# A change to a kernel

A Trainium2 kernel in Tile. Each change is traced through the code before it is run; then its result is given, and at the end why.

## The inputs

From the reference program:

~~~python
D_MODEL = 1024
BATCH = 1
SEQ = 1024
DEPTH = 2
GRID_W = 64
CTX_LEN = 256
D_MIX = D_MODEL
N_GROUPS = 4
GROUP_W = D_MIX // N_GROUPS
NA_HEADS = 4
NA_HEAD_DIM = GROUP_W // NA_HEADS
NA_WIN_R_MAX = 8
NA_WIN_C = 16
POOL_WINDOWS = (2, 4, 8, 16)
POOL_CH = GROUP_W // len(POOL_WINDOWS)
FNO_GROUPS = 4
FNO_CH = GROUP_W // FNO_GROUPS
MLA_HEADS = 4
MLA_NOPE = 64
MLA_ROPE = 32
MLA_V = GROUP_W // MLA_HEADS
MLA_Q_RANK = 256
MLA_KV_RANK = 128
ROPE_BASE = 10000.0
Q_BLOCK = 128
PROJ_SIZES = (GROUP_W, GROUP_W, GROUP_W, GROUP_W, GROUP_W, MLA_Q_RANK, MLA_KV_RANK, MLA_ROPE)
D_IN = 5 * GROUP_W + MLA_Q_RANK + MLA_KV_RANK + MLA_ROPE
N_EXPERTS = 16
EC_CAPACITY_FACTOR = 2
D_EXPERT = 1024
EPS = 1e-6
kernel_name = 'hybrid_diffusion_parallel_head_groups'
~~~

The reference program's inputs, by name, type and shape:

~~~text
x: float32 [1, 1024, 1024]
c: float32 [1, 1024]
ctx: float32 [1, 256, 1024]
c_ctx: float32 [1024]
ada_w: float32 [2, 1024, 6144]
ada_b: float32 [2, 6144]
norm1_g: float32 [2, 1024]
norm2_g: float32 [2, 1024]
w_in: float32 [2, 1024, 1696]
na_bias: float32 [2, 4, 15, 31]
pool_w: float32 [2, 4, 64, 64]
pool_scale: float32 [2, 256]
fno_w: float32 [2, 256, 256]
mla_q_norm: float32 [2, 256]
mla_w_uq: float32 [2, 256, 384]
mla_kv_norm: float32 [2, 128]
mla_w_uk: float32 [2, 128, 256]
mla_w_uv: float32 [2, 128, 256]
grp_norm: float32 [2, 4, 256]
w_out: float32 [2, 1024, 1024]
router_w: float32 [2, 1024, 16]
exp_w_gate: float32 [2, 16, 1024, 1024]
exp_w_up: float32 [2, 16, 1024, 1024]
exp_w_down: float32 [2, 16, 1024, 1024]
final_norm: float32 [1024]
~~~

## The kernel

This version passes the check below. Parts that the changes do not touch are left out, as marked.

~~~python
import itertools
import numpy as np
import concourse.bass as bass
import concourse.tile as tile
from concourse import mybir
from concourse.masks import make_identity
F32 = mybir.dt.float32
F32R = mybir.dt.float32r
I32 = mybir.dt.int32
BF16 = mybir.dt.bfloat16
AF = mybir.ActivationFunctionType
ALU = mybir.AluOpType
# ... lines 13 to 15 left out
D = 1024
# ... lines 17 to 19 left out
KT = 8
H = 4
NE = 16
# ... lines 23 to 26 left out
WIN_C = 16
NEG = -1e30
AHEAD, BEHIND = (4, 12), (3, 4)
GROUPS = (0, 2), (2, 2), (4, 4), (8, 2)
NWP, NHP = 6, 31
SMALL = (16, 28), (64, 6), (256, 8), (512, 6)
# ... lines 33 to 37 left out
def f32(ap):
    return ap.bitcast(F32)
class Line:
    def __init__(self):
        self.now, self.todo = 0, []
    def add(self, gen, delay):
        self.todo.append([self.now + delay, gen])
    def run(self, due):
        for w in [w for w in self.todo if w[0] <= due]:
            d = next(w[1], self)
            if d is self:
# ... lines 49 to 53 left out
        self.run(self.now)
    def drain(self):
        while self.todo:
            self.tick()
class Kernel:
    def __init__(self, nc, tc, a, dbg=None):
        self.nc, self.tc, self.a, self.dbg = nc, tc, a, dbg or {}
        self.pending, self.delays = [[], []], ()
    def wpage(self, shape, dt=F32, name="wp"):
        return self.sb.tile(shape, dt, name=name, tag="wp", bufs=NWP)
    def half(self, shape, dt=F32, name="hp"):
        return self.sb.tile(shape, dt, name=name, tag="hp", bufs=NHP)
    def small(self, shape, dt=F32, name="sm"):
        n = int(np.prod(shape[1:])) // (2 if dt == BF16 else 1)
        size, bufs = next((z, b) for z, b in SMALL if n <= z)
        return self.sb.tile(shape, dt, name=name, tag=f"s{size}", bufs=bufs)
    def b1(self, shape, name="b1"):
        return self.ps.tile(shape, F32, name=name, tag="b1", bufs=8 - NM)
    def m1(self, shape, name="m1"):
        return self.ps.tile(shape, F32, name=name, tag="m1", bufs=NM)
# ... lines 74 to 80 stand in the diff
    def mm(self, out, l, r, start, stop):
        self.nc.tensor.matmul(out, l, r, start=start, stop=stop)
    def mm3(self, out, lh, ll, rh, rl, start, stop):
        self.mm(out, lh, rh, start, False)
        self.mm(out, lh, rl, False, False)
        self.mm(out, ll, rh, False, stop)
    def tr(self, out, src):
        p = src.shape[0]
        self.nc.tensor.transpose(out, src, self.ident[:p, :p])
    def rstd(self, *args):
        for _ in self.rstd_steps(*args):
            pass
    def rstd_steps(self, out, ss, n, width, pool=False):
        nc = self.nc
        v = self.small([128, 16], name="rs_v")[:, :n]
        nc.vector.tensor_scalar(v, ss, 1.0 / width, EPS, op0=ALU.mult, op1=ALU.add)
        r = self.small([128, 16], name="rs_r")[:, :n]
        if pool:
            nc.gpsimd.tensor_tensor(r, v, self.mhalf[:, :n], ALU.pow)
# ... lines 100 to 105 left out
        nc.vector.tensor_tensor(t, r, r, ALU.mult)
        nc.vector.tensor_tensor(t, t, v, ALU.mult)
        nc.vector.tensor_scalar(t, t, -0.5, 1.5, op0=ALU.mult, op1=ALU.add)
        nc.vector.tensor_tensor(out, r, t, ALU.mult)
    def sumsq(self, out, src, width):
        scr = self.scr
        self.nc.scalar.activation(scr[:, :width], src, AF.Square, accum_out=out)
    def brow(self, out, row, width):
        self.nc.sync.dma_start(out, bass.AP(tensor=row.tensor, offset=row.offset, ap=[[0, 128], [1, width]]))
    def setup(self):
# ... lines 116 to 122 left out
        nc.vector.tensor_tensor(self.ident2, self.ident[:, :64], self.ident[:, 64:], ALU.add)
# ... lines 124 to 129 left out
        self.cc = cs.tile([128, KT, 32], F32, name="cc")
        nc.vector.memset(self.cc, 0.0)
        o = DEPTH * V_ROWS
        for r in range(2):
            nc.scalar.activation(self.cc[:, :, r], self.vec[:, o + 8 * r:o + 8 * r + 8], AF.Silu)
    def tables(self):
# ... lines 136 to 142 left out
        self.aff = self.cst.tile([128, NT + NTC, NE], F32, name="aff")
        self.take = self.cst.tile([128, NT + NTC, NE, 5], BF16, name="take")
        rh, rl = [self.small([128, NT + NTC], BF16, name="rowp") for _ in range(2)]
        nc = self.nc
        nc.vector.tensor_copy(rh, rows)
        nc.vector.tensor_tensor(rl, rows, rh, ALU.subtract)
        for j, r in enumerate((rh, rl)):
            nc.vector.tensor_copy(self.take[:, :, :, j], r[:, :, None].to_broadcast([128, NT + NTC, NE]))
# ... lines 151 to 154 left out
        self.before = self.cst.tile([128, 128], BF16, name="before")
        self.nc.vector.tensor_scalar(self.before, self.slots, rows[:, :1], float(-BIG), op0=ALU.subtract, op1=ALU.is_gt)
    def ada(self, i, r, ahead=0):
        nc, a = self.nc, self.a
        p, w = None, {}
        for s in range(KT + ahead):
            if s < KT:
                w[s] = [self.half([128, 1024], name="ada_w") for _ in range(2)]
# ... lines 163 to 165 left out
            k = s - ahead
            if k >= 0:
                if k == 0:
                    p = self.b1([128, 512], name="ada_p")
                for j in range(4):
                    nc.tensor.matmul(p[32 * j:32 * j + 32, :], self.cc[:, k, :],
                                     w[k][j // 2][:, (j % 2) * 512:(j % 2 + 1) * 512],
                                     start=(k == 0), stop=(k == KT - 1), tile_position=(0, 32 * j))
            if s < KT + ahead - 1:
# ... lines 175 to 178 left out
        nc.vector.tensor_tensor(m, p, b, ALU.add)
# ... lines 180 to 185 left out
    def mod_feature(self, i, m):
# ... lines 187 to 194 left out
        for c in range(2):
            nc.vector.tensor_scalar(f[:, c, 1], f[:, c, 1], 1.0, None, op0=ALU.add)
            nc.vector.tensor_tensor(f[:, c, 1], f[:, c, 1], g, ALU.mult)
# ... lines 198 to 207 left out
    def take_x(self, t):
        if t in self.early:
            return self.early.pop(t)
        if t not in self.xs:
            return self.load_x(t)
        nc, x = self.nc, self.xs.pop(t)
        place, yh, yl = self.extra
        for n in range(2):
# ... lines 216 to 219 left out
            nc.vector.tensor_tensor(x[:, s], p, x[:, s], ALU.add)
        return x
    def normed(self, t0, n):
# ... lines 223 to 230 left out
        for t in range(n):
            self.nc.vector.tensor_scalar(xn[t], xn[t], r[:, t:t + 1], None, op0=ALU.mult)
        return xn
    def normed_T(self, xn, k):
        p = self.b1([128, 512], name="xT")[:, :len(xn) * 128]
        for q, x in enumerate(xn):
            self.tr(p[:, q * 128:(q + 1) * 128], x[:, k * 128:(k + 1) * 128])
        return p
    def norm1_start(self):
        n = GROUPS[0][1]
        xn = self.normed(0, n)
        o = [self.half([128, 2, 128 * n], name="xnT") for _ in range(4)]
        for k in range(KT):
# ... lines 244 to 249 left out
    def norm1(self, i, side, start, then):
        nc = self.nc
        f = self.modf[i]
        self.hT = [[self.half([128, 1024], F32R, name=f"hT{k}") for k in range(KT)],
                   [self.wpage([128, 2, 1024], F32R, name=f"hTl{k}") for k in range(4)]]
        self.hTc = [self.wpage([128, 8, 256], F32R, name=f"hTc{j}") for j in range(2)]
        for t0, n in GROUPS:
            c = int(t0 >= NT)
            if t0 == 0 and start:
                src = lambda k: start[k // 2][:, k % 2]
            else:
                src = lambda k, xn=self.normed(t0, n): self.normed_T(xn, k)
            for k in range(KT):
                p = src(k)
# ... lines 264 to 267 left out
                nc.vector.tensor_tensor(lo, y, f32(hi), ALU.subtract)
            if t0 == 0:
                then()
            else:
                next(side, None)
# ... lines 273 to 278 left out
    def proj_latent(self, i):
# ... lines 280 to 282 left out
        def load():
            for k in range(0, KT, 2):
                raw = self.half([128, 2, 416], name="wD")
                nc.sync.dma_start(raw, a["w_in"][i, k * 128:k * 128 + 256, C_QC:C_QC + 416].rearrange(
# ... lines 287 to 289 left out
                self.split(hi, lo, raw)
                w.append((hi, lo))
        def tile(t):
            p = self.m1([128, 416], name="pD")
            for k in range(KT):
                hi, lo = w[k // 2]
                self.mm3(p, self.h(0, k, t * 128, 128), self.h(1, k, t * 128, 128), hi[:, k % 2], lo[:, k % 2],
                         k == 0, k == KT - 1)
# ... lines 298 to 303 left out
    def proj_va(self, i):
# ... lines 305 to 307 left out
        def load():
            for k in range(0, KT, 4):
                raw = self.half([128, 4, 256], name="wr")
                nc.sync.dma_start(raw, self.a["w_in"][i, k * 128:k * 128 + 512, C_VA:C_VA + 256].rearrange(
# ... lines 312 to 314 left out
                self.split(hi, lo, raw)
                w.append((hi, lo))
        def pair(t0):
            self.vA.append(self.half([128, 2, H, 2, 64], F32R, name="vA"))
            for t in (t0, t0 + 1):
                p = self.m1([128, 256], name="pV")
                for k in range(KT):
                    hi, lo = w[k // 4]
                    self.mm3(p, self.h(0, k, t * 128, 128), self.h(1, k, t * 128, 128), hi[:, k % 4], lo[:, k % 4],
                             k == 0, k == KT - 1)
                v = self.vA[-1][:, t % 2]
                self.split(v[:, :, 0], v[:, :, 1], p.rearrange("p (h d) -> p h d", h=H))
        return [(load if t == 0 else None, lambda t=t: pair(t)) for t in range(0, NT + NTC, 2)]
    def proj_feat(self, i, c0, put, putc):
        nc = self.nc
        w = {}
        def load(m):
            raw = self.half([128, 8, 128], name="fr")
            nc.sync.dma_start(raw, self.a["w_in"][i, :, c0 + m * 128:c0 + (m + 1) * 128].rearrange(
# ... lines 334 to 336 left out
            self.split(hi, lo, raw)
            w[m] = hi, lo
        def compute(m):
            hi, lo = w[m]
            p = [self.m1([128, 512], name="pF") for _ in range(2)]
            for k in range(KT):
                for n in range(2):
                    self.mm3(p[n], hi[:, k], lo[:, k], self.h(0, k, n * 512, 512), self.h(1, k, n * 512, 512),
                             k == 0, k == KT - 1)
            for n in range(2):
                put(m, n * 512, p[n])
            if putc is not None:
                p = self.m1([128, 256], name="pFc")
                for k in range(KT):
                    self.mm3(p, hi[:, k], lo[:, k], self.hTc[0][:, k], self.hTc[1][:, k], k == 0, k == KT - 1)
                putc(m, 0, p)
        return [(lambda m=m: load(m), lambda m=m: compute(m)) for m in range(2)]
    def put_q(self, tiles, alloc):
        def put(m, t0, p):
            for h in (2 * m, 2 * m + 1):
# ... lines 357 to 361 left out
                self.nc.vector.scalar_tensor_tensor(q[o], p[r], 0.125, f32(q[r]), op0=ALU.mult, op1=ALU.subtract)
        return put
    def put_k(self, tiles, alloc):
        nc = self.nc
        def put(m, t0, p):
            for h in (2 * m, 2 * m + 1):
# ... lines 368 to 372 left out
                nc.vector.tensor_tensor(lo[r], p[r], f32(hi[r]), ALU.subtract)
# ... lines 374 to 376 left out
    def pool_buf(self, n):
        alloc = self.half if n == L else self.small
        u = alloc([128, n + 16], name="pu")
# ... lines 380 to 382 left out
    def pool_weights(self, i):
# ... lines 384 to 391 left out
        nc.gpsimd.tensor_tensor(w, w, sc.rearrange("p (m f) -> p m f", m=2), ALU.mult)
# ... lines 393 to 426 left out
    def fno_weights(self, i):
# ... lines 428 to 432 left out
        raw = self.half([128, 2, 512], name="fwr")
# ... lines 434 to 438 left out
        hi = self.half([128, 2, 512], F32R, name="fwh")
        lo = self.half([128, 2, 512], F32R, name="fwl")
        self.split(hi, lo, raw)
        return raw, hi, lo
    def fourier(self, i, fl, out):
        nc, a = self.nc, self.a
        raw, wh, wl = self.fw
# ... lines 446 to 516 left out
    def fourier_ctx(self, i, fl, out):
        nc, a = self.nc, self.a
        raw, wh, wl = self.fw
# ... lines 520 to 551 left out
        for _ in self.pt_steps(*args):
# ... lines 553 to 582 left out
        self.nc.vector.tensor_reduce(rs, sums, axis=AX.X, op=ALU.add)
# ... lines 584 to 666 left out
    def bias_tables(self, i, h):
        nc, a = self.nc, self.a
        raw = self.half([128, 16, 64], name="tabr")
        nc.gpsimd.memset(raw, 0.0)
        pad = a["na_pad"]
        src = bass.AP(tensor=pad.tensor, offset=pad.offset + (i * H + h) * 15 * 128, ap=[[1, 64], [128, 15], [1, 64]])
        nc.sync.dma_start(raw[0:64, 0:15], src)
        nc.sync.dma_start(raw[64:128, 1:16], src)
        for _ in range(4):
# ... lines 676 to 785 left out
    def mla_prep(self, i, ctx_q):
        nc, a = self.nc, self.a
        vo = i * V_ROWS
        raw = self.half([128, 2, 384], name="uq")
# ... lines 790 to 793 left out
        raw = self.half([128, 512], name="ukv")
# ... lines 795 to 801 left out
        for t0 in range(0, NT + NTC, 2):
            c = t0 == NT
            do_q = ctx_q or not c
            src, kr = self.tokD[t0 // 2]
            src = [src[:, t] for t in range(2)]
            if not c:
                self.rope(kr.rearrange("p t (h d) -> p t h d", h=1), 1, t0, 2)
            rows = [self.half([128, 1024], name="qkvr") for _ in range(2)]
            ss = self.small([128, 2, 2], name="ssD")
            for t in range(2):
                if do_q:
                    self.sumsq(ss[:, 0, t:t + 1], src[t][:, :256], 256)
                self.sumsq(ss[:, 1, t:t + 1], src[t][:, 256:], 128)
# ... lines 815 to 818 left out
            for t in range(2):
                if do_q:
                    nc.vector.tensor_scalar(src[t][:, :256], src[t][:, :256], rs[:, 0, t:t + 1], None, op0=ALU.mult)
                nc.vector.tensor_scalar(src[t][:, 256:], src[t][:, 256:], rs[:, 1, t:t + 1], None, op0=ALU.mult)
            lq = self.half([128, 2, 2, 256], F32R, name="lTq") if do_q else None
            lk = self.small([128, 2, 256], F32R, name="lTkv")
            for kk in range(0 if do_q else 2, 3):
                p = self.b1([128, 256], name="lT")
                for t in range(2):
                    self.tr(p[:, t * 128:(t + 1) * 128], src[t][:, kk * 128:(kk + 1) * 128])
                o = vo + (V_QN + kk if kk < 2 else V_KN)
                hi, lo = (lq[:, 0, kk], lq[:, 1, kk]) if kk < 2 else (lk[:, 0], lk[:, 1])
                self.split(hi, lo, p, self.vec[:, o:o + 1])
            for t in range(2):
                cs = slice(t * 128, (t + 1) * 128)
                row = rows[t]
                if do_q:
                    p = self.b1([128, 384], name="qp")
                    for kk in range(2):
                        self.mm3(p, lq[:, 0, kk, cs], lq[:, 1, kk, cs], wqh[:, kk], wql[:, kk], kk == 0, kk == 1)
# ... lines 839 to 850 left out
    def head_T(self, hi, lo, src, c0, scale=None):
        n = src.shape[1]
        p = self.b1([128, 512], name="hT4")
        for t in range(n):
            self.tr(p[:96, t * 128:(t + 1) * 128], src[:, t, c0:c0 + 96])
        self.split(hi[:96], lo[:96], p[:96, :n * 128], scale)
# ... lines 857 to 866 left out
    def heads(self, h):
        self.qT[h] = [self.half([128, 1024], F32R, name=f"qT{h}") for _ in range(2)]
        self.kT[h] = [self.half([128, 1024], F32R, name=f"kT{h}") for _ in range(2)]
        q, k = self.pair
        for j in range(2):
            cols = slice(512 * j, 512 * j + 512)
            for dst, src, scale in ((self.kT[h], k[j], None), (self.qT[h], q[j], MLA_SCALE)):
                self.head_T(dst[0][:, cols], dst[1][:, cols], src, 96 * (h % 2), scale)
                yield
    def prep_d(self, i, ctx_q):
# ... lines 877 to 892 left out
        yield from self.heads(0)
        self.vD = [self.half([128, 2, H, 2, 64], F32R, name=f"vD{j}") for j in range(5)]
        hd = lambda x: x.rearrange("p t (h d) -> p t h d", h=H)
        for j in (4, 0, 1, 2, 3):
            v = self.small([128, 2, 256], name="vr")
            nc.sync.dma_start(v, self.rows(2 * j, 2, 768, 1024))
            for t in range(2):
                s = hd(v)[:, t]
                self.split(self.vD[j][:, t, :, 0], self.vD[j][:, t, :, 1], s, lo_on=nc.gpsimd)
# ... lines 902 to 908 left out
    def units_d(self, i, out):
        nc, k = self.nc, self
        class Unit:
            delays = (0, 1)
            def __init__(u, h, g, q, first):
                u.h, u.g, u.q = h, g, q
                u.first = first or u
            def scores(u):
# ... lines 917 to 922 left out
                for j, (n, rh, rl) in enumerate([(512, kh[:96, c:c + 512], kl[:96, c:c + 512]) for c in (0, 512)]
# ... lines 924 to 926 left out
                    nc.vector.tensor_reduce(mx[:, j:j + 1], u.S[j], axis=AX.X, op=ALU.max)
# ... lines 928 to 930 left out
                nc.vector.tensor_reduce(u.nm, mx, axis=AX.X, op=ALU.max, negate=True)
                yield
            def exps(u):
                if u.q == 0:
                    u.sums = k.small([128, 2, 3], name="smA")
                sm = u.first.sums[:, u.q]
                u.P = k.half([128, 1024], name="PA")
                u.Pc = k.small([128, 256], name="Pc")
                for j, P in enumerate((u.P[:, :512], u.P[:, 512:], u.Pc)):
                    nc.scalar.activation(P, u.S[j], AF.Exp, bias=u.nm, accum_out=sm[:, j:j + 1])
                    yield
            def turn(u):
                if u.q == 0:
                    u.pth, u.ptl = k.wpage([128, 8, 256], F32R, name="pth"), k.wpage([128, 8, 256], F32R, name="ptl")
                    u.pch = k.small([128, 2, 256], F32R, name="pch")
                    u.pcl = k.small([128, 2, 256], F32R, name="pcl")
                f = u.first
                qq = slice(u.q * 128, (u.q + 1) * 128)
                yield from k.pt_steps(f.pth[:, :, qq], f.ptl[:, :, qq], u.P, 8)
                yield from k.pt_steps(f.pch[:, :, qq], f.pcl[:, :, qq], u.Pc, 2)
# ... lines 951 to 972 left out
    def load_wout(self, i, ahead=1):
        self.wo = []
        raw = {}
        for s in range(KT + ahead):
            if s < KT:
                raw[s] = self.half([128, 1024], name="wor")
                self.nc.sync.dma_start(raw[s], self.a["w_out"][i, s * 128:(s + 1) * 128, :])
            k = s - ahead
            if k >= 0:
                hi = self.half([128, 1024], F32R, name="woh")
                lo = self.half([128, 1024], F32R, name="wol")
                self.split(hi, lo, raw.pop(k), lo_on=self.nc.gpsimd)
                self.wo.append((hi, lo))
            yield
    def prep(self, i, P, d=None):
        nc = self.nc
        ct = self.wpage([128, 2, 1024], name="ct")
        w = 768 if d else 1024
        nc.sync.dma_start(ct[:, :, :w], self.cat[2 * P * 128:(2 * P + 2) * 128, :w].rearrange("(t p) f -> p t f", p=128))
        if d:
            for _ in range(4):
# ... lines 994 to 997 left out
        src = [[ct[:, t, g * 256:(g + 1) * 256] for g in range(4)] for t in range(2)]
        for t in range(2):
            for g in range(w // 256):
                self.sumsq(ss[:, t, g:g + 1], src[t][g], 256)
                yield
        if d:
            o = next(iter(d.values()))
            for t in range(2):
                src[t][3] = o[:, t]
                self.sumsq(ss[:, t, 3:], src[t][3], 256)
# ... lines 1008 to 1010 left out
        for _ in self.rstd_steps(rs.rearrange("p a b -> p (a b)"), ss.rearrange("p a b -> p (a b)"), 8, 256, True):
            yield 4
        for t in range(2):
            for g in range(4):
                v = ct[:, t, g * 256:(g + 1) * 256]
                if d:
                    nc.vector.tensor_scalar(v, src[t][g], rs[:, t, g:g + 1], None, op0=ALU.mult)
# ... lines 1018 to 1023 left out
        hi, lo = [[self.half([128, 4, 256], F32R, name="cT") for _ in range(2)] for _ in range(2)]
# ... lines 1025 to 1028 left out
        for k in range(-1, KT // 2 + 1):
            if k + 1 < KT // 2:
# ... lines 1031 to 1034 left out
            for q in range(2 * k, 2 * k + 2) if 0 <= k < KT // 2 else ():
                nc.scalar.activation(hi[q // 4][:, q % 4], p[k][:, q % 2], AF.Copy, scale=gain(q))
            for q in range(2 * k - 2, 2 * k) if k >= 1 else ():
                nc.vector.scalar_tensor_tensor(lo[q // 4][:, q % 4], p[k - 1][:, q % 2], gain(q), f32(hi[q // 4][:, q % 4]),
                                               op0=ALU.mult, op1=ALU.subtract)
            yield
        self.cT[P] = hi, lo
        for t in range(2):
            x = self.wpage([128, 2, 1024], name="xm")
            nc.sync.dma_start(x[:, 0], self.tile_of(self.xin, 2 * P + t))
            self.xm[2 * P + t] = x
    def vectors(self, i, c):
# ... lines 1047 to 1055 left out
        nc.vector.scalar_tensor_tensor(a2, a2, 1.0, g2, op0=ALU.add, op1=ALU.mult)
        yield
    def merge(self, i, with_ctx):
        nc, a = self.nc, self.a
        self.slot = self.small([128, NT, NE], name="slot")
        self.slot_c = self.small([128, NTC, NE], name="slotc") if with_ctx else None
        rw = self.small([128, KT, 32], name="rw")
        nc.gpsimd.memset(rw, 0.0)
        nc.sync.dma_start(rw[:, :, :16], a["router_w"][i].rearrange("(k p) e -> p k e", p=128))
        def mix(t, h2T):
            p = [self.m1([128, 512], name="mixp") for _ in range(2)]
# ... lines 1067 to 1069 left out
            for m in range(2):
                ws = slice(m * 512, (m + 1) * 512)
                for k in range(KT):
                    self.mm3(p[m], ch[k // 4][:, k % 4, c], cl[k // 4][:, k % 4, c], self.wo[k][0][:, ws], self.wo[k][1][:, ws],
                             k == 0, k == KT - 1)
                    line.tick()
                line.add(residual(t, p, m, ss, h2T), 1)
        def residual(t, p, m, ss, h2T):
# ... lines 1078 to 1080 left out
            nc.vector.tensor_tensor(mg[:, s], p[m], gt1[:, s], ALU.mult)
            nc.vector.tensor_tensor(x[:, s], x[:, s], mg[:, s], ALU.add)
# ... lines 1083 to 1089 left out
            nc.vector.tensor_tensor(s2, ss[:, :1], ss[:, 1:], ALU.add)
            for _ in self.rstd_steps(r2, s2, 1, 1024, True):
# ... lines 1092 to 1099 left out
                nc.scalar.activation(h2T[:, 4 * j:4 * j + 4, q], tp[j], AF.Copy)
            for j in range(2):
                s = slice(j * 512, (j + 1) * 512)
                nc.vector.scalar_tensor_tensor(mg[:, s], x[:, s], r2, a2[:, s], op0=ALU.mult, op1=ALU.mult)
                late = t >= 2 * n - 2
                (nc.vector if late else nc.gpsimd).tensor_tensor(mg[:, s], mg[:, s], b2[:, s], ALU.add)
                yield 2 if late or not j else 3
            nc.sync.dma_start(self.tile_of(self.hrow, t), mg)
            turn(0)
            yield
            put(0)
            yield
            turn(1)
            yield
            put(1)
            yield
            if t % 2:
                yield from self.router(rw, h2T, t - 1)
                yield
# ... lines 1119 to 1125 stand in the diff
        with self.tc.manual_schedule(engines={E.PE, E.DVE, E.Activation}):
            for P in range(n):
                if P + 1 < n:
                    line.add(self.prep(i, P + 1), 0)
                    if P + 1 == 4:
                        line.run(line.now)
                        line.add(self.vectors(i, 1), 0)
                        line.run(line.now)
                h2T = self.wpage([128, 8, 256], name="h2T")
                for t in (2 * P, 2 * P + 1):
                    mix(t, h2T)
        if i + 1 < DEPTH:
            line.add((2 for _ in self.ada(i + 1, 0, ahead=2)), 0)
        line.drain()
    def router(self, rw, h2T, t0):
        nc = self.nc
        p = self.b1([128, 256], name="lg")
        for k in range(KT):
            s = 32 * (k % 4)
            nc.tensor.matmul(p[s:s + 32], rw[:, k], h2T[:, k], start=(k < 4), stop=(k >= 4), tile_position=(0, s))
# ... lines 1146 to 1154 left out
        nc.vector.tensor_reduce(mx, lg, axis=AX.X, op=ALU.max)
        e = self.small([128, 2, 16], name="lex")
        nc.vector.tensor_tensor(e, lg, mx[:, :, None].to_broadcast([128, 2, 16]), ALU.subtract)
# ... lines 1158 to 1160 left out
        nc.vector.tensor_reduce(mx, e, axis=AX.X, op=ALU.add)
        nc.vector.reciprocal(mx, mx)
        aff = self.aff[:, t0:t0 + 2]
        nc.vector.tensor_tensor(aff, e, mx[:, :, None].to_broadcast([128, 2, 16]), ALU.mult)
# ... lines 1165 to 1167 left out
        nc.gpsimd.tensor_tensor(rest, aff, g[0], ALU.subtract)
        nc.gpsimd.tensor_copy(g[1], rest)
        nc.gpsimd.tensor_tensor(g[2], rest, g[1], ALU.subtract)
    def lists(self, t0, n, cap):
        nc = self.nc
        full = cap == 128
        w = 64 if full else 128
        r, c = 16 * n * 128 // w, min(w, cap)
        p = self.b1([128, w], name="afT")[:r]
        for j in range(r // 32):
            u, h = j % (n // 2), j // (n // 2)
            nc.tensor.matmul(p[32 * j:32 * j + 32], self.aff[:, t0 + 2 * u:t0 + 2 * u + 2].rearrange("p t e -> p (t e)"),
                             self.ident[:, w * h:w * h + w], start=True, stop=True, tile_position=(0, 32 * j))
        cur, spare = [self.small([128, w], name="tks")[:r] for _ in range(2)]
        nc.vector.tensor_copy(cur, p)
        vals = self.small([128, c], name="tkv")[:r]
        for q in range(c // 8):
            s = slice(8 * q, 8 * q + 8)
            nc.vector.max(out=vals[:, s], in_=cur)
            if q + 1 < c // 8:
                nc.vector.match_replace(out=spare, in_to_replace=vals[:, s], in_values=cur, imm_value=-1.0)
            cur, spare = spare, cur
            yield
        if full:
            vals = yield from self.join(vals[:r // 2], vals, True)
        return vals
# ... lines 1194 to 1198 left out
    def join(self, x, y, full=False):
# ... lines 1200 to 1205 left out
        m, o = [self.small([128, 128], name="tkm")[:n, :2 * w if full else w] for _ in range(2)]
# ... lines 1207 to 1210 left out
        while d:
# ... lines 1212 to 1218 left out
    def best_four(self):
        self.best = None
        v = yield from self.lists(0, 4, CAP)
        v = yield from self.join(v[:32], v)
        self.best = yield from self.join(v[:16], v)
    def best_six(self):
        v = yield from self.lists(4, 2, CAP)
        v = yield from self.join(v[:16], v)
        while self.best is None:
            yield
        v = yield from self.join(self.best, v)
        self.best = v, v
    def best_all(self):
        v = yield from self.lists(6, 2, CAP)
        v = yield from self.join(v[:16], v)
        while type(self.best) is not tuple:
            yield
        yield from self.assign(0, NT, self.best[0], v, CAP)
        self.first = self.columns(0)
    def best_ctx(self):
        v = yield from self.lists(NT, NTC, CAPC)
        yield from self.assign(NT, NTC, v[:16], self.second(v), CAPC)
    def assign(self, t0, nt, x, y, cap):
# ... lines 1242 to 1245 left out
        nc.vector.tensor_reduce(least, m, axis=AX.X, op=ALU.min)
        d = self.small([16, 16], name="chd")
        nc.vector.tensor_scalar(d, self.ident[:16, :16], least, None, op0=ALU.mult)
# ... lines 1249 to 1257 left out
        with nc.allow_low_precision("counts up to 8"):
            nc.vector.tensor_reduce(above[:, 0], x[:, :, :16].rearrange("p t e -> p e t"), axis=AX.X, op=ALU.add)
# ... lines 1260 to 1267 left out
        nc.vector.scalar_tensor_tensor(v, pos, float(-BIG), x[:, :nt], op0=ALU.add, op1=ALU.mult)
        slot = self.slot_c if t0 else self.slot
        nc.vector.tensor_tensor(slot, v[:, :, :16], v[:, :, 16:], ALU.add)
        yield
    def columns(self, e, ctx=False):
        nc = self.nc
        t0, nt = (NT, NTC) if ctx else (0, NT)
        s = (self.slot_c if ctx else self.slot)[:, :, e:e + 1]
        hot = self.small([128, nt, 128], BF16, name="hot")
        if ctx:
            nc.vector.tensor_tensor(hot.rearrange("p t (j c) -> p t j c", c=32),
                                    s[:, :, :, None].to_broadcast([128, nt, 4, 32]),
                                    self.slots[:, None, None, :32].to_broadcast([128, nt, 4, 32]), ALU.is_equal)
        else:
            nc.vector.tensor_tensor(hot, s.to_broadcast([128, nt, 128]), self.slots[:, None, :].to_broadcast([128, nt, 128]),
                                    ALU.is_equal)
        p = self.b1([128, 5], name="tkp")
        for t in range(nt):
            self.mm(p, hot[:, t], self.take[:, t0 + t, e], t == 0, t == nt - 1)
        ii = self.small([128, 1], I32, name="tkii")
        if ctx:
            row = self.small([128, 1], name="tkfc")
            nc.vector.tensor_reduce(row, p[:, :2], axis=AX.X, op=ALU.add)
            nc.vector.tensor_tensor(ii, row, self.quarter, ALU.add)
        else:
            with nc.allow_low_precision("a row's number"):
                nc.vector.tensor_reduce(ii, p[:, :2], axis=AX.X, op=ALU.add)
            if e == NE - 1:
                self.place_of = self.small([128, 1], name="tkfc")
                nc.vector.tensor_copy(self.place_of, ii)
        g = self.small([128, 1], name="tkg")
        nc.vector.tensor_reduce(g, p[:, 2:], axis=AX.X, op=ALU.add)
        return ii, g
    def moe(self, i, with_ctx):
        nc, a = self.nc, self.a
        last = i == DEPTH - 1
        def weights():
            order = []
            for e in range(NE + 1):
                if e < NE:
# ... lines 1308 to 1321 stand in the diff
            nc.gpsimd.indirect_dma_start(out=xg, out_offset=None, in_=self.hrow[0],
                                         in_offset=bass.IndirectOffsetOnAxis(ap=idl, axis=0))
            return xg
        stream = weights()
# ... lines 1326 to 1356 stand in the diff
            for k in range(KT):
                hi, lo, raw = ready.pop(0)
                late.append((k, raw))
                for n in range(2):
# ... lines 1361 to 1408 stand in the diff
                    s = slice(n * 512, (n + 1) * 512)
                    self.split(yh[:, s], yl[:, s], y[:, s])
                self.extra = place, yh, yl
# ... lines 1412 to 1422 stand in the diff
                q = self.small([128, 256], name="gt2q")
                row = self.mods[i][1, 5 * D:6 * D]
                nc.sync.dma_start(q, bass.AP(tensor=row.tensor, offset=row.offset, ap=[[256, 4], [0, 32], [1, 256]]))
# ... lines 1426 to 1434 stand in the diff
            prep_x(cur)
        for e in range(NE):
            nxt = gather(e + 1) if e + 1 < NE else None
            if e == NE - 3:
                rows = self.half([128, 1024], name="iota")
                self.brow(rows, a["k_iota"][0], 1024)
# ... lines 1441 to 1446 stand in the diff
                gt2, gt2q = gates()
            if prev is not None:
                down(e - 1, prev)
            prep_h(cur)
            prev, cur = cur, nxt
        ready += stream
        if not last:
            self.latent = self.proj_latent(i + 1)
            self.latent[0][0]()
# ... lines 1456 to 1466 stand in the diff
        nc, a = self.nc, self.a
        fn = self.half([128, 1024], name="fn")
        self.brow(fn, a["final_norm"], 1024)
        tiles = {}
        for t0 in range(0, NT + 2, 2):
            if t0 < NT:
                ss = self.small([128, 2], name="ss1")
                tiles[t0] = ss, [self.take_x(t0 + t) for t in range(2)]
                for t in range(2):
                    self.sumsq(ss[:, t:t + 1], tiles[t0][1][t], 1024)
            if t0:
                ss, xs = tiles.pop(t0 - 2)
                r = self.small([128, 2], name="rs1")
                self.rstd(r, ss, 2, 1024, True)
                for t, x in enumerate(xs):
                    if t == 0:
                        nc.vector.scalar_tensor_tensor(x, x, r[:, :1], fn, op0=ALU.mult, op1=ALU.mult)
                    else:
                        nc.scalar.activation(x, x, AF.Copy, scale=r[:, 1:])
                        nc.gpsimd.tensor_tensor(x, x, fn, ALU.mult)
# ... lines 1487 to 1490 left out
    def layer(self, i, stop=None):
# ... lines 1492 to 1494 left out
        self.xacc, self.hrow = [[self.dr.tile([n, D], F32, name=f"{nm}{i}{n}") for n in ((L,) if last else (L, LC))]
                                for nm in ("xacc", "hrow")]
        self.cat = self.dr.tile([rows, D], F32, name=f"cat{i}")
# ... lines 1498 to 1504 left out
        def keep_heads(g, t0, n, one=False):
            o = {}
            per = 8 if one else min(n, 4)
            def put(h, t):
                j = t // per
                if j not in o:
                    o[j] = (self.wpage if one else self.half if n > 2 else self.small)([128, per, 256], name="oh")
# ... lines 1512 to 1521 left out
        if i == 0:
            start = self.norm1_start()
            ada = self.ada(0, 0)
            next(ada)
            chunks[0][0]()
            for _ in ada:
                pass
# ... lines 1529 to 1531 left out
        ada = (x for r in (1, 2) for x in self.ada(i, r, ahead=2))
        self.norm1(i, ada, start, lambda: None)
        cp = nc.scalar.activation
        fl, pu, puc = {}, {}, {}
# ... lines 1536 to 1540 left out
        def put_pl(m, t0, p):
            if t0 == 0:
                pu[m] = self.pool_buf(L)
            cp(pu[m][:, 8 + t0:8 + t0 + 512], p, AF.Copy)
# ... lines 1545 to 1565 left out
        def four():
            self.fw = self.fno_weights(i)
            yield
            yield from self.fourier(i, fl, keep(2, 0))
# ... lines 1570 to 1572 left out
        def pool():
            pw = self.pool_weights(i)
            yield
            yield from self.pool_mix(pw, [pu[0], pu[1]], L, keep(1, 0))
            if not last:
                yield from self.pool_mix(pw, [puc[0], puc[1]], LC, keep(1, NT))
# ... lines 1579 to 1581 left out
        for n, (_, compute) in enumerate(chunks):
# ... lines 1583 to 1585 left out
            next(ada, None)
            if n in side:
                next(side[n], None)
        for g in (ada, mla, fo, po):
            for _ in g:
                pass
        self.qA, self.kA, self.kAc = qa, ka, kac
        self.mixers(i, last, keep_heads, qac)
        for g, nm in enumerate("abcd"):
# ... lines 1595 to 1606 left out
    def mixers(self, i, last, keep_heads, qc):
        self.tabs = {}
        units = []
        def add(make, put_done):
# ... lines 1611 to 1616 left out
        if not last:
            add(lambda put: self.ctx_units(lambda h: (qc[h],) * 2, lambda h: self.kAc[h],
                                           lambda h: [self.vA[4][:, c, h] for c in range(2)], put),
                keep_heads(0, NT, NTC))
        a0 = add(lambda put: self.units_a(i, put), keep_heads(0, 0, NT))
        d0 = len(units)
        if not last:
# ... lines 1624 to 1629 left out
            add(lambda put: self.ctx_units(q, k, lambda h: [self.vD[4][:, c, h] for c in range(2)], put),
                keep_heads(3, NT, NTC))
        keep_d = keep_heads(3, 0, NT, True)
        d1 = add(lambda put: self.units_d(i, put), keep_d)
        for _ in self.bias_tables(i, 0):
            pass
# ... lines 1636 to 1641 left out
        late = [(d1 + 8 * h - 6, self.heads(h)) for h in range(1, H)]
        self.cT, self.xm, self.vecs = {}, {}, {}
        def vectors():
            self.own = self.vectors(i, 0)
            next(self.own)
            yield
        side += [(d1 + 18, self.load_wout(i)), (d1 + 33, vectors()), (d1 + 22, self.prep(i, 0, keep_d[0].tiles))]
        def steps(side):
            s = 0
            live = []
            while s < len(units) + 5 or live:
                live += [g for t, g in side if max(t, 0) == s]
                for g in list(live):
                    if next(g, self) is self:
# ... lines 1656 to 1658 left out
        self.pipeline(units, steps(side), steps(late))
    def run(self, stop=None):
        tc = self.tc
        with tc.tile_pool(name="cst", bufs=1) as self.cst, tc.tile_pool(name="sb", bufs=1) as self.sb, \
                tc.tile_pool(name="ps", bufs=1, space=bass.MemoryType.PSUM) as self.ps, \
                tc.tile_pool(name="dr", bufs=1, space=bass.MemoryType.DRAM) as self.dr:
            self.modf = {}
            self.mods = [self.dr.tile([2, 6 * D], F32, name=f"mods{i}") for i in range(DEPTH)]
# ... lines 1667 to 1670 left out
            for i in range(DEPTH):
                self.layer(i, stop if stop and stop[1] is None else (stop[0] if stop and stop[1] == i else None))
# ... lines 1673 to 1675 left out
def constants():
# ... lines 1677 to 1684 left out
    st = np.clip(q - WIN_C // 2, 0, 64 - WIN_C)
    m = np.where((kc >= st) & (kc < st + WIN_C), 0.0, NEG)
# ... lines 1687 to 1692 left out
    for g, w in enumerate((2, 4, 8, 16)):
# ... lines 1694 to 1708 left out
    for s, f in enumerate((np.cos, np.sin)):
# ... lines 1710 to 1712 left out
    def parts(x):
# ... lines 1714 to 1716 left out
        hi = u.astype(np.uint32).view(np.float32)
# ... lines 1718 to 1720 left out
    k["k_dft"] = np.stack([parts(np.cos(an) / 256), parts(np.sin(an) / 256)], 1)
    h = np.arange(256)
    an = 2 * np.pi * ((h[:, None] * h[None]) % 256) / 256
    k["k_dftc"] = parts(np.concatenate([np.cos(an) / 128, -np.sin(an) / 128]))
    return {n: np.ascontiguousarray(v, np.float32) for n, v in k.items()}
def arrays_of(inputs):
    f = {n: np.ascontiguousarray(v) for n, v in inputs.items()}
    pad = np.zeros((DEPTH, H, 15, 128), np.float32)
    pad[:, :, :, 48:79] = f.pop("na_bias")[:, :, :, ::-1]
    f["na_pad"] = pad
    f["x"] = np.concatenate([f["x"][0], f.pop("ctx")[0]])
# ... lines 1732 to 1743 left out
def kernel(**inputs):
    import concourse.bacc as bacc
    from concourse.bass_utils import run_bass_kernel_spmd
# ... lines 1747 to 1749 left out
    aps["out"] = nc.dram_tensor("out", (L, D), F32, kind="ExternalOutput").ap()
# ... lines 1751 to 1753 left out
    return r.results[0]["out"].reshape(1, L, D)
~~~

## The check

Each version is built for the chip and then run in the instruction-level simulator with its race detector on. The run must end, and the outputs must be finite and agree with the reference within bounds. A version can fail by a data race, a semaphore race, a deadlock, NaN or inf, wrong values, a read of memory that it has not written, or a refusal by the build. The simulator fills memory that was never written with NaN and refuses most reads of bytes that still belong to an earlier tile. Tile gives a tile its slot at its first write; tiles of one tag take their slots in the order in which the code first writes them, while other ready work may be reordered; a deadlock over slots is found when the kernel is built. The race detector takes semaphore waits and drains, with what follows from them, as order. Queue order serves between TensorE's matmuls and transposes, except in the row-tile case below; on another engine it does not order a compute instruction's write after an earlier compute instruction's read, whatever the distance. It also counts as data races, when nothing orders them, two engines on one PSUM bank and 32-partition quadrant, reads included; two matmuls from different row tiles of one tiling mode into one bank and quadrant; and two Pool instructions in which different Q7 cores both read or both write the same 16 partitions, the cores being counted from each operand's start partition. A wait on an engine's compute instruction covers its earlier compute instructions. Most reads of SBUF or PSUM bytes last written under another tensor's name are refused, padding included.

## Change 1, to the kernel above

~~~diff
--- before.py
+++ after.py
@@ -74,7 +74,7 @@
     def split(self, hi, lo, src, scale=None, lo_on=None):
         if scale is None:
             self.nc.scalar.activation(hi, src, AF.Copy)
-            (lo_on or self.nc.vector).tensor_tensor(lo, src, f32(hi), ALU.subtract)
+            self.parted = (lo_on or self.nc.vector).tensor_tensor(lo, src, f32(hi), ALU.subtract)
         else:
             self.nc.scalar.activation(hi, src, AF.Copy, scale=scale)
             self.nc.vector.scalar_tensor_tensor(lo, src, scale, f32(hi), op0=ALU.mult, op1=ALU.subtract)
@@ -1119,7 +1119,7 @@
                 if t // 2 in then:
                     yield from then[t // 2]()
         n = 5 if with_ctx else 4
-        then = {1: self.best_four, 2: self.best_six, 3: self.best_all, 4: self.best_ctx}
+        then = {1: self.best_four, 2: self.best_six, 3: self.best_all}
         line = Line()
         line.add(self.own, 6)
         E = mybir.EngineType
@@ -1308,14 +1308,21 @@
                     order += [a["exp_w_gate"][i, e], a["exp_w_up"][i, e]]
                 if e:
                     order.append(a["exp_w_down"][i, e - 1])
-            for n, w in enumerate(order):
-                for k2 in range(4):
-                    raw = self.wpage([128, 2, 1024], name="ewr")
-                    nc.sync.dma_start(raw, w[k2 * 256:(k2 + 1) * 256, :].rearrange("(k p) f -> p k f", p=128))
+            parts = [(w[r:r + 256, :], n < NE * 3) for n, w in enumerate(order) for r in range(0, D, 256)]
+            if with_ctx:
+                first = [(w[r:r + 256, :], False) for w in (order[0], order[1], order[4]) for r in range(0, D, 256)]
+                end = parts[-4 - 2 * len(first):]
+                parts[-len(end):] = [x for n, z in enumerate(first) for x in (end[2 * n], end[2 * n + 1], z)] + end[-4:]
+            for n, (w, parted) in enumerate(parts):
+                raw = self.wpage([128, 2, 1024], name="ewr")
+                nc.sync.dma_start(raw, w.rearrange("(k p) f -> p k f", p=128))
+                if not parted:
+                    yield None, None, raw
+                else:
                     for kk in range(2):
                         hi = self.half([128, 1024], F32R, name="ewh")
                         lo = self.half([128, 1024], F32R, name="ewl")
-                        self.split(hi, lo, raw[:, kk], lo_on=nc.gpsimd if n * KT + 2 * k2 + kk < AHEAD[i] else None)
+                        self.split(hi, lo, raw[:, kk], lo_on=nc.gpsimd if 2 * n + kk < AHEAD[i] else None)
                         yield hi, lo, raw[:, kk]
         def gather_tokens(idl):
             xg = self.half([128, 1024], name="xg")
@@ -1326,31 +1333,65 @@
         ready = [next(stream) for _ in range(AHEAD[i] - BEHIND[i])]
         xg0 = gather_tokens(self.first[0])
         ready += [next(stream) for _ in range(BEHIND[i])]
-        takes = {}
+        takes, takes_c = {}, {}
         def take(e):
             if e < NE:
-                takes[e] = (self.columns(e) if e else self.first), self.columns(e, True) if with_ctx else (None, None)
+                takes[e] = self.columns(e) if e else self.first
+                if with_ctx and e > 2:
+                    takes_c[e] = self.columns(e, True)
         take(0)
         if with_ctx:
             hq, xq = [v[1].rearrange("r (j f) -> (r j) f", j=4) for v in (self.hrow, self.xacc)]
         def gather(e):
-            st = {}
-            (idl, st["gate"]), (idc, st["gate_c"]) = takes.pop(e)
-            st["to"] = idl, idc
-            st["xg"] = gather_tokens(idl) if e else xg0
-            if with_ctx:
-                xc = self.small([128, 256], name="xgc")
-                nc.gpsimd.indirect_dma_start(out=xc, out_offset=None, in_=hq,
-                                             in_offset=bass.IndirectOffsetOnAxis(ap=idc, axis=0))
-                st["xc"] = xc
+            st = {"to": takes.pop(e)}
+            st["xg"] = gather_tokens(st["to"][0]) if e else xg0
             return st
+        def gather_ctx(e, st):
+            st["toc"] = takes_c.pop(e) if e in takes_c else self.columns(e, True)
+            st["xc"] = self.small([128, 512] if e == 0 else [128, 256], name="xgc")[:, :256]
+            nc.gpsimd.indirect_dma_start(out=st["xc"], out_offset=None, in_=hq,
+                                         in_offset=bass.IndirectOffsetOnAxis(ap=st["toc"][0], axis=0))
         def prep_x(st):
             sh, sl = [self.half([128, 8, 128], F32R, name="xs") for _ in range(2)]
             self.pt_split(sh, sl, st["xg"], 8)
             st["x"] = (sh, sl)
-            if with_ctx:
+            if "xc" in st:
                 st["c"] = self.ctxT(st["xc"])
-        def gemm(xT, xc, pc, ahead=True):
+        def shares(pc, xc, k, raw):
+            for j in range(4):
+                nc.tensor.matmul(pc[32 * j:32 * j + 32, :], xc[:, k % 2, k // 2], raw[:, j * 256:(j + 1) * 256],
+                                 start=(k == 0), stop=(k == KT - 1), tile_position=(0, 32 * j))
+        def first_ctx():
+            raw = yield
+            st = first
+            st["c"] = self.ctxT(st["xc"], 512)
+            cx = self.b1([128, 2, 256], name="cx0")
+            for m in range(2):
+                for k in range(0, KT, 2):
+                    for kk in range(2):
+                        shares(cx[:, m], st["c"], k + kk, raw[:, kk])
+                    if m and k == KT - 2:
+                        ctx_inner(st, cx, 512)
+                    raw = yield
+            xc = self.ctxT(st["gc"], 512)
+            cx = self.b1([128, 256], name="cx0")
+            for k in range(0, KT, 2):
+                for kk in range(2):
+                    shares(cx, xc, k + kk, raw[:, kk])
+                if k == KT - 2:
+                    ctx_out(st, cx, 512)
+                raw = yield
+        def ctx_inner(st, cx, size=256):
+            gc = st["gc"] = self.small([128, size], name="egc")[:, :256]
+            nc.scalar.activation(gc, cx[:, 0], AF.Silu)
+            nc.vector.tensor_tensor(gc, cx[:, 1], gc, ALU.mult)
+        def ctx_out(st, cx, size=256):
+            idc, gate = st["toc"]
+            yc = self.small([128, size], name="eyc")[:, :256]
+            nc.vector.scalar_tensor_tensor(yc, cx, gate, gt2q, op0=ALU.mult, op1=ALU.mult)
+            nc.gpsimd.indirect_dma_start(out=xq, out_offset=bass.IndirectOffsetOnAxis(ap=idc, axis=0),
+                                         in_=yc, in_offset=None, compute_op=ALU.add)
+        def gemm(xT, xc, pc, ahead=True, beside=None):
             p = [self.m1([128, 512], name="moeP") for _ in range(2)]
             sh, sl = xT
             late = []
@@ -1361,48 +1402,54 @@
                     s = slice(n * 512, (n + 1) * 512)
                     self.mm3(p[n], sh[:, k], sl[:, k], hi[:, s], lo[:, s], k == 0, k == KT - 1)
                 if xc is not None and len(late) == 4:
-                    for kk, r in late:
-                        for j in range(4):
-                            nc.tensor.matmul(pc[32 * j:32 * j + 32, :], xc[:, kk % 2, kk // 2],
-                                             r[:, j * 256:(j + 1) * 256], start=(kk == 0), stop=(kk == KT - 1),
-                                             tile_position=(0, 32 * j))
+                    for late_k in late:
+                        shares(pc, xc, *late_k)
                     late = []
-                if ahead or len(ready) < KT - 1 - k:
+                if beside:
+                    next(beside, None)
+                if ahead or len(ready) < KT - (0 if with_ctx else 1) - k:
                     ready.extend(itertools.islice(stream, 1))
+                while ready and ready[0][0] is None:
+                    share0.send(ready.pop(0)[2])
+                    if ahead:
+                        ready.extend(itertools.islice(stream, 1))
             return p
         def gate_up(e, st, nxt):
-            cx = self.b1([128, 2, 256], name="cx") if with_ctx else None
             xc = st.get("c")
-            pg = gemm(st["x"], xc, cx[:, 0] if with_ctx else None)
+            cx = self.b1([128, 2, 256], name="cx") if xc is not None else [None] * 2
+            cg, cu = (cx[:, 0], cx[:, 1]) if xc is not None else cx
+            pg = gemm(st["x"], xc, cg, beside=ctx_lists if e == 0 else None)
             g = self.half([128, 1024], name="eg")
             for n in range(2):
                 nc.scalar.activation(g[:, n * 512:(n + 1) * 512], pg[n], AF.Silu)
-            if nxt is not None:
+            if nxt is not None and (e or not with_ctx):
                 prep_x(nxt)
-            pu = gemm(st["x"], xc, cx[:, 1] if with_ctx else None)
+            if e == 0 and with_ctx:
+                for _ in ctx_lists:
+                    pass
+                gather_ctx(1, nxt)
+                prep_x(nxt)
+            pu = gemm(st["x"], xc, cu)
             for n in range(2):
                 s = slice(n * 512, (n + 1) * 512)
                 nc.vector.tensor_tensor(g[:, s], pu[n], g[:, s], ALU.mult)
             st["g"] = g
-            if with_ctx:
-                gc = self.small([128, 256], name="egc")
-                nc.scalar.activation(gc, cx[:, 0], AF.Silu)
-                nc.vector.tensor_tensor(gc, cx[:, 1], gc, ALU.mult)
-                st["gc"] = gc
+            if xc is not None:
+                ctx_inner(st, cx)
         def prep_h(st):
             hh, hl = [self.half([128, 8, 128], F32R, name="ehs") for _ in range(2)]
             self.pt_split(hh, hl, st["g"], 8)
             st["h"] = (hh, hl)
-            if with_ctx:
+            if "gc" in st:
                 st["hc"] = self.ctxT(st["gc"])
         def down(e, st):
-            cx = self.b1([128, 256], name="cx") if with_ctx else None
+            cx = self.b1([128, 256], name="cx") if "hc" in st else None
             p = gemm(st["h"], st.get("hc"), cx, e != NE - 2)
             y = self.half([128, 1024], name="ey")
-            idl, idc = st["to"]
+            idl, gate = st["to"][:2]
             for n in range(2):
                 s = slice(n * 512, (n + 1) * 512)
-                nc.vector.scalar_tensor_tensor(y[:, s], p[n], st["gate"], gt2[:, s], op0=ALU.mult, op1=ALU.mult)
+                nc.vector.scalar_tensor_tensor(y[:, s], p[n], gate, gt2[:, s], op0=ALU.mult, op1=ALU.mult)
             if e == NE - 1:
                 yh, yl = [self.half([128, 1024], F32R, name="eyp") for _ in range(2)]
                 for n in range(2):
@@ -1412,11 +1459,8 @@
             if e < NE - 1 or not last:
                 nc.gpsimd.indirect_dma_start(out=self.xacc[0], in_=y, in_offset=None, compute_op=ALU.add,
                                              out_offset=bass.IndirectOffsetOnAxis(ap=idl, axis=0))
-            if with_ctx:
-                yc = self.small([128, 256], name="eyc")
-                nc.vector.scalar_tensor_tensor(yc, cx, st["gate_c"], gt2q, op0=ALU.mult, op1=ALU.mult)
-                nc.gpsimd.indirect_dma_start(out=xq, out_offset=bass.IndirectOffsetOnAxis(ap=idc, axis=0),
-                                             in_=yc, in_offset=None, compute_op=ALU.add)
+            if cx is not None:
+                ctx_out(st, cx)
         def gates():
             g, q = self.half([128, 1024], name="gt2"), None
             if with_ctx:
@@ -1426,9 +1470,20 @@
             self.mod_row(g, i, 5, 0)
             return g, q
         cur, prev = gather(0), None
+        ctx_lists, share0 = None, first_ctx()
+        next(share0)
         if with_ctx:
+            first = cur
             prep_x(cur)
             take(1)
+            def lists(behind):
+                steps = self.best_ctx()
+                with self.tc.issue_after(behind):
+                    for _ in steps:
+                        break
+                yield
+                yield from steps
+            ctx_lists = lists(self.parted.ins)
         else:
             gt2, gt2q = gates()
             take(1)
@@ -1441,6 +1496,11 @@
             if e == NE - 2:
                 place = self.half([128, 1024], F32R, name="place")
                 nc.vector.tensor_scalar(place, rows, self.place_of, None, op0=ALU.is_equal)
+            if with_ctx and e:
+                if e + 1 < NE:
+                    gather_ctx(e + 1, nxt)
+                if e == NE - 3:
+                    gather_ctx(0, first)
             take(e + 2)
             gate_up(e, cur, nxt)
             if with_ctx and e == 0:
@@ -1456,11 +1516,11 @@
         self.xin = self.xacc
         self.xs = {t: self.load_x(t) for t in range(NT)}
         down(NE - 1, prev)
-    def ctxT(self, x):
+    def ctxT(self, x, size=256):
         p = self.b1([128, 2, 128], name="cxT")
         for s in range(2):
             self.tr(p[:, s], x[:, s * 128:(s + 1) * 128])
-        o = self.small([128, 2, 4, 32], name="cxo")
+        o = self.small([128, size], name="cxo")[:, :256].rearrange("p (s j t) -> p s j t", s=2, j=4)
         self.nc.vector.tensor_copy(o.rearrange("p s j t -> p s (j t)"), p)
         return o
     def final(self):
~~~

### Trace

1. The hunks, in order.
 - `split` keeps the result of its unscaled subtract in `self.parted`.
 - `merge` drops `4: self.best_ctx` from `then`.
 - `weights` becomes a list `parts`. With context it repeats twelve parts, unsplit, near the end (tags `wp`, `hp`).
 - `takes` is separated from `takes_c`, `gather` from `gather_ctx`. The first expert's `xgc` is 512 wide (tag `s512`).
 - `shares`, `first_ctx`, `ctx_inner` and `ctx_out` are new, with PSUM tile `cx0` in `b1`.
 - `gemm` gains `beside`, a new threshold and a loop over unsplit heads.
 - `gate_up`, `prep_h` and `down` test for keys.
 - The setup adds `lists`, and the expert loop calls `gather_ctx`. `ctxT` takes a size.

2. Stream order. `order` has 48 weights: g0, u0, then g_e, u_e, d_{e-1}, and last d15. Thus `order[4]` is d0. `n < NE * 3` is always true for ordinary weights. `parts` has 192 entries, `first` 12 and `end` 28, which are g14, u14, d13, g15, u15, d14, d15. The assignment replaces 28 by 40: a z part follows every two ordinary parts, hence every four split items, and d15 stays whole. Slices of 256 rows give [128, 2, 1024]. Old `n * KT + 2 * k2 + kk` equals the new `2 * n + kk`, so the Pool share is unchanged.

3. Can `gemm` pop an item whose `hi` is None? `AHEAD[0]` is 4, so `ready` holds four. Each k pops one and adds one. After g14's fourth item z0 is the head; the `while` sends it and adds another. The loop runs after every pop and extend, so a z never waits at the head for a pop. This closes for `ahead` true.

4. `down(14)` has `ahead` false. It starts with d14 items 0 to 3.
 - k=0: 3 < 8, z10 is added. k=1: 3 < 7, item 4. k=2: 3 < 6, item 5. k=3: 3 < 5, item 6; z10 is sent and three remain.
 - k=4: 2 < 4, item 7. k=5: 2 < 3, z11. k=6: 2 < 2 is false. k=7: pop item 7, 1 < 1 is false; z11 is the head and is sent.
 
 `ready` is empty, and `ready += stream` brings exactly the eight d15 items. The old threshold also ended at zero here. In layer 1 no z exists and the threshold is the old one.

5. Does `first_ctx` take exactly twelve sends? `next(share0)` stops at the first `yield`. Sends 1 to 4 are gate 0, 5 to 8 up 0, the eighth calls `ctx_inner`. Send 9 builds `ctxT(st["gc"], 512)`, send 12 calls `ctx_out` and halts at a `yield`. z0..z11 are twelve, so no StopIteration. The z parts are gate, up, down in that order, k rising by 2, matching `raw[:, kk]` with `k + kk`.

6. Who writes `first["xc"]` before send 1? `gather_ctx(0, first)` runs at e = 13, and z0 reaches the head in `gate_up(14)`. `gt2q` is set after `gate_up(0)`. In layer 1 `first` is unbound, but nothing is sent. The local `first` in `weights` is a separate name. This closes.

7. Context columns. `take(e)` fills `takes_c` for e > 2. Expert 1 uses `columns(1, True)` inside `gate_up(0)`, after `for _ in ctx_lists`; expert 2 does so at e=1; expert 3 pops what `take(3)` made at e=1. All follow `assign`, which writes `slot_c`. At e=14 expert 15 is gathered, at e=15 none. Each `gather_ctx` precedes `prep_x(nxt)`. All sixteen experts thus contribute once: 0 through the z parts, 1 to 15 as usual.

8. Does dropping `best_ctx` lose a reader or writer? `self.aff[:, 8:10]` and `take` are written by the router at t=9, and `line.drain()` ends `merge` before. No printed line reads `slot_c` between. `take(1)` and `take(2)` ask no context columns. `lists` uses w=128, r=32 and two `tks` in `s256`; `vals` is 32 wide in `s64`.

9. Generator use: `for _ in steps: break` leaves `steps` alive, as a name holds it, so `yield from steps` resumes. `issue_after` is left before the outer yield. Its edge goes to an instruction already traced, so it cannot form a cycle of dependencies alone. `self.parted.ins` is evaluated when `lists(...)` is called, with `split` already run for the weights. Whether the returned object carries `.ins` is not printed.

10. PSUM. `cx0` [128, 2, 256] F32 is 2 KiB, one bank. The up group's `start` clears the gate's bits; the Trainium skill's PSUM page says bits are cleared and not data, and the gate group closed at its k=7. The gate sum survives. The four column tiles write different quadrants. Ordinary `cx` groups interleave with `cx0`, but two live tiles never share a bank. `ctx_inner` reads after both groups end. `cx0` holds one of 8 − NM banks from z0 to z7, beside one `cx` and transients; NM is left out, so that headroom cannot be counted exactly.

11. Could `wp` deadlock with six slots? At worst `late` holds four items on two raws, `ready` holds a z and two items on one raw, and a new raw makes five. Concretely, in `gate_up(14)` at k=2, late items 0 to 2 use two raws, with item 3, z0, and items 4 and 5 (one raw): four raws in all. At k=3 `shares` is traced before the extend. After z11, four d15 raws follow with no older raw pending: at most five. `hp` gains nothing, as a z makes no halves.

12. Small tags. In `s512` (6): first's `xgc`, `cxo`, `egc`, second `cxo`, `eyc`, plus the main `hot`. The main `hot` of `take(15)` is traced before z0, and `cxo` is finished before the second one: never six live. In `s16` (28), the first expert's columns add three tiles held until `down(14)`; the five per expert over about three iterations stay near 18 to 20. In `s256` (8) at e=2: `slot`, `gt2q`, three `cxo`, `egc`, `xgc`, `hot` are eight, with `hot` and `xgc` finished before `eyc`.

13. Widths. `[:, :256]` of a 512 tile is written and read over the same 256 columns, so no unwritten padding is touched. `p (s j t)` with s=2, j=4 gives t=32, and `xc[:, k % 2, k // 2]` matches the old index. Indirect DMA operands stay [128, 256].

14. Expert 0's accumulate into `xq` comes inside `down(14)`, before expert 14's own. The Trainium skill's DMA page warns that overlapping accumulates lose additions unless the earlier semaphore is waited on; both go through the `xacc` tile, whose accesses Tile tracks and orders. The addends are the same, so only rounding order differs.

15. Missing keys. Expert 0 has no "c" in `gate_up(0)`: `cx` becomes two Nones and `xc is not None` guards `shares`. `prep_h` at e=0 sees no "gc", and `down(0)` has `cx` None. `first["gc"]` appears only after those calls. `self.first` has two elements, so `st["to"][:2]` unpacks.

16. Weighing. No fault was met. The riskiest new accesses are the reads of z parts and the long-lived `cx0`; the former close with the count in step 4, the latter with separate banks. Remaining doubt lies in the unseen NM and in `.ins`. The forecast is a pass.

Verdict before the run: it passes the check (chance of passing: 80 in 100).

### Result

The version passed the check. It also gave the right result on a Trainium2 chip.

## Why change 1 passed

A near version read memory that it had not written, or went out of bounds:

~~~text
RuntimeError: Attempt to read data for sbuf tensor slotc_7353 (id: 1065) accessed memory that's potentially conflicting with
  - lex_8935 (line 69, 
~~~

From that version to this one:

~~~diff
--- before.py
+++ after.py
@@ -1338,5 +1338,5 @@
             if e < NE:
                 takes[e] = self.columns(e) if e else self.first
-                if with_ctx and e > 1:
+                if with_ctx and e > 2:
                     takes_c[e] = self.columns(e, True)
         take(0)
~~~

The change moves the first write of `slot_c` later. `4: self.best_ctx` leaves `merge`, and the lists run as `beside` in the first `gemm` of `gate_up(0)`, drained by `for _ in ctx_lists`. `assign` writes `slot_c` only there. The loop, however, calls `take(e + 2)` before `gate_up(e, cur, nxt)`, so at e = 0 `take(2)` comes before that write in the code.

The guard `e > 2` makes `take(2)` build only the main columns. Expert 1's context columns come from `gather_ctx(1, nxt)` after the drain, expert 2's from `gather_ctx(2, nxt)` at e = 1, and expert 3's from `take(3)` at e = 1. All follow `assign`.

With `e > 1`, `take(2)` called `columns(2, True)`, whose `hot` compare reads `slot_c` before any write. The message names both sides: the read of `slotc_7353` meets bytes of `lex_8935`. Each tile holds 32 F32 values per partition (NTC = 2), so both use tag `s64`. The old `merge` protected this read by finishing `best_ctx` first.

The deciding rule comes from the check's description and the message: most reads of SBUF or PSUM bytes last written under another tensor's name are refused, so a tile has to be written before it is read. The near version on a chip is not run; by its code it would likely take stale numbers as slots.

The trace in hindsight. Step 7 decided it: it followed `take(3)`, `columns(1, True)` and expert 2's call, and placed each after `assign`. Step 8 added that `take(1)` and `take(2)` ask for no context columns. One detail is false: step 12 says that the first expert's context columns add three tiles held until `down(14)`. `columns(0, True)` makes three `s16` tiles, but `row` is last read by the add that writes `ii`, so only `ii` and `g` are held. The slip errs on the safe side. The last step ranks the z parts and `cx0` as riskiest, while the near version broke at the `slot_c` read that step 7 had closed. The result settles the two doubts left open: `.ins` on the returned object in step 9, and bank headroom with the unprinted NM in step 10. Step 8's width of 32 rests on the unprinted CAPC, and step 12's "near 18 to 20" is an estimate; neither caused a refusal.

To carry over. When a change delays the producer of a tile, list every prefetching reader in code order, here `take(e + 2)` at the first trip, and check that its guard skips all calls that come before the new first write.
